# A change to a kernel

A Trainium2 kernel in raw Bass for eight cores. Each change is traced through the code before it is run; then its result is given, and at the end why.

## The inputs

From the reference program:

~~~python
D_MODEL = 1024
BATCH = 8
SEQ = 2048
DEPTH = 2
DEC_BATCH = 128
DEC_SEQ = 1
D_PLE = 256
EPS = 1e-6
CONV_W = 4
D_A = D_MODEL
A_BLOCKS = 8
A_BLK = D_A // A_BLOCKS
LRU_C = 8.0
D_B = D_MODEL
HD_B = 64
H_B = D_B // HD_B
N_B = 128
G_B = 2
CONV_DIM_B = D_B + 2 * G_B * N_B
CHUNK_B = 128
D_C = 2 * D_MODEL
H_C = 16
DK_C = 128
DV_C = D_C // H_C
HK_C = H_C * DK_C
CHUNK_C = 64
SUB_C = 16
N_AB = (DEPTH + 1) // 2
N_C = DEPTH // 2
IN_AB = 2 * D_A + D_B + CONV_DIM_B + H_B
IN_C = 2 * HK_C + 2 * D_C
F32 = jnp.float32
def setup_inputs(seed: int = 0) -> dict:
    key = jax.random.key(seed)
    ks = jax.random.split(key, 40)
    def nrm(k, shape, s):
        return s * jax.random.normal(k, shape, F32)
    a0 = jax.random.uniform(ks[15], (N_AB, D_A), F32, 0.9, 0.999)
    sa = a0 ** (1.0 / LRU_C)
    a_lam = jnp.log(sa) - jnp.log1p(-sa)
    dt0 = jnp.exp(jax.random.uniform(ks[18], (N_AB, H_B), F32, np.log(1e-3), np.log(0.1)))
    b_dt_bias = dt0 + jnp.log(-jnp.expm1(-dt0))
    b_a_log = jnp.log(jax.random.uniform(ks[19], (N_AB, H_B), F32, 1.0, 16.0))
    return {
        'x_prompt': nrm(ks[0], (BATCH, SEQ, D_MODEL), 1.0),
        'x_sample': nrm(ks[1], (DEC_BATCH, DEC_SEQ, D_MODEL), 1.0),
        'p_prompt': nrm(ks[2], (DEPTH, BATCH, SEQ, D_PLE), 1.0),
        'p_sample': nrm(ks[3], (DEPTH, DEC_BATCH, DEC_SEQ, D_PLE), 1.0),
        'state_a_h': nrm(ks[4], (N_AB, DEC_BATCH, D_A), 0.5),
        'state_a_conv': nrm(ks[5], (N_AB, DEC_BATCH, CONV_W - 1, D_A), 1.0),
        'state_b_ssm': nrm(ks[6], (N_AB, DEC_BATCH, H_B, HD_B, N_B), 0.3),
        'state_b_conv': nrm(ks[7], (N_AB, DEC_BATCH, CONV_W - 1, CONV_DIM_B), 1.0),
        'state_c': nrm(ks[8], (N_C, DEC_BATCH, H_C, DK_C, DV_C), 0.3),
        'norm_w': 1.0 + nrm(ks[9], (DEPTH, D_MODEL), 0.02),
        'norm_f': 1.0 + nrm(ks[10], (D_MODEL,), 0.02),
        'ab_w_in': nrm(ks[11], (N_AB, D_MODEL, IN_AB), D_MODEL ** -0.5),
        'a_conv_w': nrm(ks[12], (N_AB, CONV_W, D_A), 0.5),
        'a_conv_b': nrm(ks[13], (N_AB, D_A), 0.01),
        'a_w_r': nrm(ks[14], (N_AB, A_BLOCKS, A_BLK, A_BLK), A_BLK ** -0.5),
        'a_b_r': nrm(ks[16], (N_AB, D_A), 0.01),
        'a_w_i': nrm(ks[17], (N_AB, A_BLOCKS, A_BLK, A_BLK), A_BLK ** -0.5),
        'a_b_i': nrm(ks[20], (N_AB, D_A), 0.01),
        'a_lam': a_lam,
        'b_conv_w': nrm(ks[21], (N_AB, CONV_W, CONV_DIM_B), 0.5),
        'b_conv_b': nrm(ks[22], (N_AB, CONV_DIM_B), 0.01),
        'b_dt_bias': b_dt_bias,
        'b_a_log': b_a_log,
        'b_d': 1.0 + nrm(ks[23], (N_AB, H_B), 0.02),
        'b_norm_w': 1.0 + nrm(ks[24], (N_AB, D_B), 0.02),
        'ab_w_out': nrm(ks[25], (N_AB, D_A + D_B, D_MODEL), (D_A + D_B) ** -0.5),
        'c_w_in': nrm(ks[26], (N_C, D_MODEL, IN_C), D_MODEL ** -0.5),
        'c_lb': nrm(ks[27], (DEPTH, HK_C), 0.1),
        'c_norm_w': 1.0 + nrm(ks[28], (N_C, D_C), 0.02),
        'c_w_out': nrm(ks[29], (N_C, D_C, D_MODEL), D_C ** -0.5),
        'ple_proj': nrm(ks[30], (DEPTH, D_PLE, D_MODEL), D_PLE ** -0.5),
        'ple_gate': nrm(ks[31], (DEPTH, D_MODEL, D_MODEL), D_MODEL ** -0.5),
    }
~~~

## The kernel

This version passes the check below. Parts that the changes do not touch are left out, as marked.

~~~python
import numpy as np
import concourse.bass as bass
import concourse.mybir as mybir
from concourse.bass_utils import run_bass_kernel_spmd
from contextlib import ExitStack
F32, BF16 = mybir.dt.float32, mybir.dt.bfloat16
AF = mybir.ActivationFunctionType
ALU = mybir.AluOpType
AX = mybir.AxisListType
TH = 1024
NS = 16
NCOL = TH + NS
# ... lines 13 to 28 left out
    def wait_ge(self, sem, name, count):
        if count and self.passed.get(name, 0) < count:
            self.raw.wait_ge(sem, count)
            self.passed[name] = count
class Signal:
    def __init__(self, nc, es, counts, engine, name, step=1):
        self.sem = es.enter_context(nc.semaphore(name))
        self.counts, self.engine, self.name, self.step = counts, engine, name, step
        self.n = 0
    def up(self, *key):
        self.n += self.step
        self.counts.value[(self.name, *key)] = self.n
        self.engine.latest = (self.sem, self.name, self.n)
        return self.sem, self.step
    def at(self, *key):
        return self.sem, self.name, self.counts.look((self.name, *key))
    def close(self):
        self.counts.value[(self.name, "end")] = self.n
class Marks:
# ... lines 48 to 52 left out
    def at(self, *key):
        found = self.counts.value.get(("mark", *key))
        if found is None:
            return None, None, 0
        name, n = found
# ... lines 58 to 64 stand in the diff
        self.held = [None] * 8
    def space(self, first, width):
        pair = self.pairs[first // 2]
        return pair[:, :] if width == 2 else pair[:, 512 * (first % 2):512 * (first % 2) + 512]
    def take(self, *key, group="R"):
        firsts = self.SINGLES[group]
        first = firsts[self.n[group] % len(firsts)]
        self.n[group] += 1
        self.before, self.held[first] = (self.held[first], None), key
        self.counts.value[("bank", *key)] = (first, 1)
        return self.space(first, 1)
    def take_pair(self, group, *key):
        first = self.GROUPS[group][self.n[group] % len(self.GROUPS[group])]
        self.n[group] += 1
        self.before = tuple(self.held[first:first + 2])
# ... lines 80 to 82 left out
    def emptied(self, i=0):
        if self.before[i] is None:
            return None, None, 0
        return self.marks.at("emptied", *self.before[i])
    def of(self, *key):
        return self.space(*(self.counts.look(("bank", *key)) or (0, 2)))
    def empty(self, engine, *key):
        self.marks.put(engine, "emptied", *key)
# ... lines 91 to 95 left out
def weight_order():
    out = []
    for ps in range(2):
        out += [("a_x", 0, ps), ("b_x", 0, ps), ("a_g", 0, ps), ("b_bc", 0, ps), ("a_x", 1, ps), ("a_g", 1, ps), ("b_x", 1, ps)]
        out += [("ab_out", 0, ps), ("b_z", 0, ps), ("ab_out", 1, ps), ("b_z", 1, ps), ("ab_out", 2, ps), ("ab_out", 3, ps)]
        out += [("ple_g", 0, ps), ("ple_p", 0, ps), ("ple_g", 1, ps)]
        for p in range(8):
            if p == 5:
                out += [("c_out", 0, ps), ("c_out", 1, ps)]
            out += [("c_v", p, ps), ("c_g", p, ps), ("c_f", p, ps), ("c_q", p, ps)]
        out += [("c_out", 2, ps), ("c_out", 3, ps)]
        out += [("ple_g", 2, ps), ("ple_p", 1, ps), ("ple_g", 3, ps)]
    return out
def weight_source(D, name, i):
    if name in ("a_x", "a_g"):
        return D["ab_w_in"], 0, 8, (0 if name == "a_x" else 1024) + 512 * i, 512
    if name == "b_x":
        return D["ab_w_in"], 0, 8, 3072 + 512 * i, 512
    if name == "b_bc":
        return D["ab_w_in"], 0, 8, 4096, 512
    if name == "b_z":
        return D["ab_w_in"], 0, 8, 2048 + 512 * i, 512
    if name == "ab_out":
        return D["ab_w_out"], 1024 * (i // 2), 8, 512 * (i % 2), 512
    if name == "c_out":
        return D["c_w_out"], 1024 * (i // 2), 8, 512 * (i % 2), 512
    if name == "ple_g":
        return D["ple_gate"][i // 2], 0, 8, 512 * (i % 2), 512
    if name == "ple_p":
        return D["ple_proj"][i], 0, 2, 0, 1024
    col = {"c_q": 0, "c_f": 2048, "c_v": 4096, "c_g": 6144}[name]
    return D["c_w_in"], 0, 8, col + 256 * i, 256
HEAD = {"g": 0.0, "f": 0.22, "ln": 0.40, "q": 0.42, "fs": 0.34, "hk": 0.60, "hl": 0.62, "exp": 0.75, "hkv": 1.05, "A": 1.16, "hc": 1.20,
        "kv": 1.36, "S": 1.38, "ho": 1.50, "o": 1.74, "hn": 1.95, "fin": 2.05}
def head_order(ps):
# ... lines 131 to 134 left out
    for p in range(8):
        out += [(2 * p - 0.42, "v0", p), (2 * p + 0.58, "v1", p)]
    out += [(9.10 + 0.25 * c, "op", c) for c in range(8)]
# ... lines 138 to 152 stand in the diff
            slots = [ROUND[(at + k) % RING] for k in range(n)]
            at += n
        out.append((slots[0], sorted({held[k] for k in slots if held[k] >= 0})))
        for k in slots:
            held[k] = i
    return out
BLOCK_A = {"dg": -0.50, "x": 0.0, "cv": 0.60, "ri": 1.30, "ag": 1.34, "aa": 1.70, "sq": 1.90, "mix": 2.10}
CONV_B = {"bdg": -0.30, "bx": 0.0, "bcv": 0.80, "bs": 0.85}
def a_order(ps):
    out = [(c + at, st, c) for c in range(8) for st, at in BLOCK_A.items()]
    out += [(0.30 + 0.70 * k + at, st, k) for k in range(12) for st, at in CONV_B.items() if ps == 0 or st != "bs"]
    out += [(6.50, "dt", 0), (6.90, "da", 0)]
# ... lines 165 to 172 stand in the diff
        out += [(0.3, "zs", 0), (0.31, "zs", 1)]
# ... lines 174 to 181 stand in the diff
def seam_order(ps, layer):
    halves = (0, 1) if layer else (1,)
    out = []
# ... lines 185 to 190 left out
    for u in range(2):
        out += [(p0 + 8 * u + c, "pg", u, c) for c in range(8)] + [(p0 + 8 * u + c + 2.5, "sq", u, c) for c in range(8)]
# ... lines 193 to 227 left out
def write_program(counts):
    nc = bass.Bass("TRN2", target_bir_lowering=False)
    D = {k: nc.dram_tensor(k, list(v), F32, kind="ExternalInput").ap() for k, v in IN_SHAPES.items()}
    O = {k: nc.dram_tensor(k, list(v), F32, kind="ExternalOutput").ap() for k, v in OUT_SHAPES.items()}
    scr_bc = nc.dram_tensor("scr_bc", [4, 2048], F32, kind="Internal").ap()
    with ExitStack() as es:
# ... lines 234 to 236 left out
        def signal(engine, name, step=1):
            s = Signal(nc, es, counts, engine, name, step)
            sems[name] = s.sem
            signals.append(s)
            return s
# ... lines 242 to 246 left out
            def take(self, name, shape, dtype=F32):
                size = (2 if dtype == BF16 else 4) * int(np.prod(shape[1:]))
                t = nc.alloc_sbuf_tensor_at(name, list(shape), dtype, offset=self.at)
                self.at += -(-size // 32) * 32
                assert self.at <= nc.sbuf_usable_end, name
                return t
# ... lines 253 to 255 left out
        mle = keep.take("mle", [128, 128])
        mgt = keep.take("mgt", [128, 128])
        onesF = keep.take("onesF", [128, 128])
        identB = keep.take("identB", [128, 128], BF16)
# ... lines 260 to 322 left out
        xbcT = r.take("xbcT", [128, 12, TH], BF16)
# ... lines 324 to 329 left out
        Sb, Rm, Ee, cbm, xtm, btm, xdt, xdt2, ytmp, yy, ynb, ssq = ([] for _ in range(12))
# ... lines 331 to 404 left out
        yo = [r.take(f"yo{i}", [128, 1024]) for i in range(3)]
# ... lines 406 to 413 left out
        sq = r.take("sq", [128, 4, 512], BF16)
# ... lines 415 to 419 left out
        bank = Banks([es.enter_context(nc.psum_tensor(f"pb{i}", [128, 1024], F32)) for i in range(4)], marks, counts)
# ... lines 421 to 423 left out
        def weight_slots(key):
            _, _, kc, _, ncols = weight_source(D, key[0], key[1])
# ... lines 426 to 429 left out
        w_in = [signal(pool, f"w_in{i}", 16) for i in range(RING)]
        def weight(key):
            _, _, kc, _, ncols = weight_source(D, key[0], key[1])
# ... lines 433 to 451 left out
        hS_in = [signal(sp, f"hS_in{i}", 16) for i in range(2)]
        hS_out = [signal(sp, f"hS_out{i}", 16) for i in range(2)]
        y_out = [signal(sp, f"y_out{i}", 16) for i in range(3)]
# ... lines 455 to 461 stand in the diff
        p_v, p_f, p_q, p_g, p_A, p_kt, p_kv, p_o, p_hn = (
            signal(pe, n) for n in ("p_v", "p_f", "p_q", "p_g", "p_A", "p_kt", "p_kv", "p_o", "p_hn"))
        p_hs = signal(pe, "p_hs")
        p_fin = signal(pe, "p_fin")
        a_dv, a_x, a_sq, a_nrm = (signal(act, n) for n in ("a_dv", "a_x", "a_sq", "a_nrm"))
        a_ax, a_xc, a_ri, a_aa, a_sqrt, a_ag = (signal(act, n) for n in ("a_ax", "a_xc", "a_ri", "a_aa", "a_sqrt", "a_ag"))
        a_dt, a_bx, a_xbc, a_xt, a_dec, a_seg, a_Sb, a_z, a_sqz, a_rz, a_yt = (
            signal(act, n) for n in ("a_dt", "a_bx", "a_xbc", "a_xt", "a_dec", "a_seg", "a_Sb", "a_z", "a_sqz", "a_rz", "a_yt"))
        a_smp = signal(act, "a_smp")
        a_pt, a_hb, a_pg = (signal(act, n) for n in ("a_pt", "a_hb", "a_pg"))
        a_v, a_f, a_q, a_g, a_ln, a_sce, a_e1, a_em, a_kt, a_osq, a_hn, a_rs = (
            signal(act, n) for n in ("a_v", "a_f", "a_q", "a_g", "a_ln", "a_sce", "a_e1", "a_em", "a_kt", "a_osq", "a_hn", "a_rs"))
# ... lines 474 to 480 left out
        d_Rm, d_W, d_xdt, d_y1, d_S, d_yz, d_yn = (signal(dve, n) for n in ("d_Rm", "d_W", "d_xdt", "d_y1", "d_S", "d_yz", "d_yn"))
# ... lines 482 to 500 left out
        def samples_out(ps, name, half):
            return ps == (0 if (name, half) == ("ab_out", 0) else 1)
# ... lines 503 to 509 left out
        def half_of(layer):
            return ("ab_out", b_slot) if layer == 0 else ("c_out", lambda k: mix_slot(8 + k))
# ... lines 512 to 522 left out
        def tensor_program():
# ... lines 524 to 543 left out
            def square_sum(ps, w, u, c):
# ... lines 545 to 560 left out
                T.matmul(pb[:, :], lhsT=onesB[:], rhs=sq[:, c % 4, :], start=c == 0, stop=c == 7).then_inc(*p_nrm.up(ps, w, u, c))
# ... lines 562 to 601 left out
            def branch_a(ps):
                for st, c in a_order(ps):
                    s = c % 2
                    if st == "dt":
# ... lines 606 to 612 left out
                        i.then_inc(*p_dt.up(ps))
                    elif st == "dts":
# ... lines 615 to 619 left out
                        i.then_inc(*p_dt.up("s"))
                    elif st == "bx":
# ... lines 622 to 627 left out
                        proj_normed(pb, weight(key), fcol, ps, 0).then_inc(*p_bx.up(ps, c))
                        if ps == 0:
# ... lines 630 to 632 left out
                            proj(pb, weight(key), fcol, xnT, TH, NS).then_inc(*p_bx.up("s", c))
                        if c % 4 == 3:
                            marks.put(pe, "w_free", key)
                    elif st == "bcv":
# ... lines 637 to 644 left out
                        i.then_inc(*p_bcv.up(ps, c))
# ... lines 646 to 688 left out
            def out_block(ps, name, half, c, slots):
# ... lines 690 to 695 left out
                for t0 in (0, 512):
                    for k in range(8):
                        i = T.matmul(pb[:, t0:t0 + 512], lhsT=w[:, k, (c % 4) * 128:(c % 4) * 128 + 128], rhs=mixT[:, slots[k], t0:t0 + 512],
                                     start=k == 0, stop=k == 7)
                i.then_inc(*p_out.up(name, ps, half, c))
                if c % 4 == 3 and samples_out(ps, name, half):
# ... lines 702 to 704 left out
                    for c4 in range(4):
                        for k in range(8):
                            i = T.matmul(pb[:, 16 * c4:16 * c4 + 16], lhsT=w[:, k, c4 * 128:c4 * 128 + 128], rhs=mixT[:, slots[k], TH:TH + NS],
                                         start=k == 0, stop=k == 7)
                    i.then_inc(*p_out.up(name + "s", half, c))
                if c % 4 == 3:
                    marks.put(pe, "w_free", key)
# ... lines 712 to 718 stand in the diff
                            i = T.matmul(pb[:, 128 * k:128 * k + 128], lhsT=part[:], rhs=dta[:].rearrange("p j h -> p (j h)"), start=True, stop=True)
                        i.then_inc(*p_dec.up(ps))
                        continue
                    if st == "zs":
                        pe.wait_ge(*weight_here(("b_z", m, ps)))
# ... lines 724 to 726 left out
                        for i4 in range(4):
                            i = proj(pb[:, 16 * i4:16 * i4 + 16], weight(("b_z", m, ps)), 128 * i4, xnT, TH, NS)
                        i.then_inc(*p_z.up("s", m))
                        continue
                    if st == "op":
                        pe.wait_ge(*d_mix.at(ps, 7))
                        out_block(ps, "ab_out", 0, m, range(8))
# ... lines 734 to 739 left out
                        continue
                    if st in ("dI", "hq"):
                        continue
# ... lines 743 to 760 stand in the diff
                        pe.wait_ge(*bank.emptied(1))
                        pe.wait_ge(*d_Rm.at(ps, m))
                        for q in range(2):
                            i = T.matmul(pb[:, 512 * q:512 * q + 512], lhsT=mgtB[:], rhs=Rm[g][:, 4 * q:4 * q + 4, :].rearrange("p h t -> p (h t)"), start=True, stop=True)
                        i.then_inc(*p_seg.up(ps, m))
                    elif st == "z":
# ... lines 767 to 769 left out
                        for gg in range(2):
                            wz = weight(("b_z", gg, ps))
                            pe.wait_ge(*weight_here(("b_z", gg, ps)))
                            for kc in range(8):
                                i = T.matmul(pb[:, 512 * gg:512 * gg + 512], lhsT=xnT[:, kc, cs], rhs=wz[:, kc, :], start=kc == 0, stop=kc == 7)
                        i.then_inc(*p_z.up(ps, m))
                        if m == 14:
# ... lines 777 to 789 stand in the diff
                        for h in range(8):
                            hc = slice(h * 64, (h + 1) * 64)
                            T.matmul(pb[:, hc], lhsT=dI[:, 8 * g + h, :], rhs=xtm[g][:, hc], start=True, stop=False)
# ... lines 793 to 804 stand in the diff
                        for i4 in range(4):
                            i = T.transpose(pv[:, i4 * 128:(i4 + 1) * 128], ynb[g][:, i4 * 128:(i4 + 1) * 128], identB[:])
                        i.then_inc(*p_yt.up(ps, m))
                ended("pe", ("b", ps))
# ... lines 809 to 850 left out
            def seam(ps, layer):
                for st, u, c in seam_order(ps, layer):
# ... lines 853 to 856 left out
                    elif st == "pg":
                        key, pkey = ("ple_g", 2 * layer + c // 4, ps), ("ple_p", layer, ps)
# ... lines 859 to 931 left out
            def layer_c(ps):
                for st, h in head_order(ps):
# ... lines 934 to 944 left out
                    elif st == "sx":
# ... lines 946 to 948 left out
                        pe.wait_ge(*a_xbc.at("s", 11))
# ... lines 950 to 956 left out
                        pe.wait_ge(*d_smp.at("E"))
# ... lines 958 to 960 left out
                    elif st == "sf":
# ... lines 962 to 964 left out
                        pe.wait_ge(*d_smp.at("sq"))
# ... lines 966 to 1003 left out
                    elif st == "A":
# ... lines 1005 to 1008 left out
                        pv = pb[:, 0:512].bitcast(BF16)
# ... lines 1010 to 1016 left out
                        for j in range(NCH):
                            cs = slice(j * 128, (j + 1) * 128)
# ... lines 1019 to 1029 left out
                    elif st == "o":
# ... lines 1031 to 1035 left out
                        for j in range(NCH):
                            cs = slice(j * 128, (j + 1) * 128)
# ... lines 1038 to 1092 left out
        def scalar_program():
# ... lines 1094 to 1105 left out
            def x_block(ps, u, c):
                if c % 2 == 0:
                    act.wait_ge(*p_x.at(ps, u, c))
                    pb = bank.of("x", ps, u, c)
                    A.copy(out=hT[:, c, u * 512:(u + 1) * 512], in_=pb[:, :]).then_inc(*a_x.up(ps, u, c))
                    bank.empty(act, "x", ps, u, c)
            def square(ps, w, u, c):
                if w == 0:
                    act.wait_ge(*(a_x if c % 2 == 0 else d_x).at(ps, u, c))
# ... lines 1115 to 1168 left out
            def branch_a(ps):
                n = ncols_of(ps)
                for st, c in a_order(ps):
# ... lines 1172 to 1177 left out
                    elif st == "dts":
                        act.wait_ge(*p_dt.at("s"))
# ... lines 1180 to 1188 left out
                    elif st == "bx":
                        cidx = conv_block(c)[2]
                        act.wait_ge(*p_bx.at(ps, c))
                        if c > 1:
                            act.wait_ge(*p_bcv.at(ps, c - 2))
# ... lines 1194 to 1199 left out
                        if ps == 0:
                            act.wait_ge(*p_bx.at("s", c))
# ... lines 1202 to 1204 left out
                    elif st == "bcv":
                        act.wait_ge(*p_bcv.at(ps, c))
                        pb = bank.of("bcv", ps, c)
                        A.activation(out=xbcT[:, c, :], in_=pb, func=AF.Silu, bias=vcol("b_conv_b", conv_block(c)[2]), scale=1.0).then_inc(*a_xbc.up(ps, c))
                        bank.empty(act, "bcv", ps, c)
                    elif st == "bs":
                        act.wait_ge(*d_bcs.at(c))
                        A.activation(out=xbcsT[:, conv_block(c)[2], :], in_=bcs[s][:], func=AF.Silu).then_inc(*a_xbc.up("s", c))
# ... lines 1213 to 1249 left out
                    elif st == "ag":
                        act.wait_ge(*p_ag.at(ps, c))
                        act.wait_ge(*d_u.at(ps, c, 0))
                        pb = bank.of("a_g", ps, c)
                        A.activation(out=xc[s][:, 0:TH], in_=pb, func=AF.Silu).then_inc(*a_ag.up(ps, c))
                        bank.empty(act, "a_g", ps, c)
# ... lines 1256 to 1266 left out
                    elif st == "sq":
                        act.wait_ge(*d_aa.at(ps, c))
                        A.activation(out=rr[s][:, 0:n], in_=rr[s][:, 0:n], func=AF.Sqrt, scale=-0.25, bias=0.25).then_inc(*a_sqrt.up(ps, c))
            def branch_b(ps):
                for st, m in b_order(ps):
                    if st == "dec":
                        act.wait_ge(*p_dec.at(ps))
                        pb = bank.of("dec", ps)
                        A.activation(out=eall[:].rearrange("p a j h -> p (a j h)"), in_=pb[:, 0:384], func=AF.Exp).then_inc(*a_dec.up(ps))
                        bank.empty(act, "dec", ps)
# ... lines 1277 to 1290 left out
                    if st == "xt":
                        act.wait_ge(*p_xt.at(ps, m))
                        if m > 1:
                            act.wait_ge(*p_yd.at(ps, m - 2))
                        if j == 0:
                            A.copy(out=Sb[g][:], in_=Sssm[:, 512 * g:512 * (g + 1)]).then_inc(*a_Sb.up(ps, m))
                        pb = bank.of("xt", ps, m)
# ... lines 1298 to 1304 stand in the diff
                            act.wait_ge(*p_yd.at(ps, m - 2))
                        pb = bank.of("seg", ps, m)
                        A.activation(out=Ee[g][:].rearrange("p h t -> p (h t)"), in_=pb, func=AF.Exp).then_inc(*a_seg.up(ps, m))
                        bank.empty(act, "seg", ps, m)
# ... lines 1309 to 1315 left out
                    elif st == "sb" and j < NCH - 1:
# ... lines 1317 to 1319 left out
                    elif st == "sq":
# ... lines 1321 to 1326 left out
                    elif st == "yt":
                        act.wait_ge(*p_yt.at(ps, m))
                        pb = bank.of("yt", ps, m)
                        if m == 1:
                            act.wait_ge(*p_out.at("ab_out", ps, 0, 7))
# ... lines 1332 to 1335 left out
                        bank.empty(act, "yt", ps, m)
# ... lines 1337 to 1383 left out
            def layer_c(ps):
                n = ncols_late(ps)
                for st, h in head_order(ps):
# ... lines 1387 to 1396 left out
                    elif st == "g":
# ... lines 1398 to 1401 left out
                        A.activation(out=c_sgate[h % 3][:, 0:TH], in_=pb, func=AF.Silu).then_inc(*a_g.up(ps, h))
# ... lines 1403 to 1445 left out
                    elif st == "exp":
                        if ps == 1:
                            act.wait_ge(*a_ln.at(ps, h))
                            if h > 1:
                                act.wait_ge(*l_hs.at("S", h - 2, 1))
# ... lines 1451 to 1464 left out
                    elif st == "hc":
                        for u in range(2):
                            act.wait_ge(*d_hs.at("S", h, u))
# ... lines 1468 to 1516 left out
        def vector_program():
            V = nc.vector
            def setup():
                dve.wait_ge(*k_con.at("id"))
                V.tensor_copy(out=identB[:], in_=identF[:]).then_inc(*d_con.up("identB"))
# ... lines 1522 to 1591 left out
            def branch_a(ps):
                n = ncols_of(ps)
                sl = slice(TH, TH + NS)
                for st, c in a_order(ps):
                    s = c % 2
                    if st == "dt":
                        pb = bank.of("dt", ps)
                        dve.wait_ge(*p_dt.at(ps))
# ... lines 1600 to 1605 left out
                    elif st == "bdg":
                        cidx = conv_block(c)[2]
                        if c > 1:
                            dve.wait_ge(*p_bcv.at(ps, c - 2))
# ... lines 1610 to 1613 left out
                        for kk in range(4):
                            V.tensor_scalar(out=dgB[s][:, kk, :], in0=identB[:], scalar1=vcol("b_conv_w", kk * 12 + cidx), scalar2=None, op0=ALU.mult).then_inc(
                                *(d_bdg.up(ps, c) if kk == 3 else d_bdg.up(ps, c, kk)))
                    elif st == "bs":
                        cidx = conv_block(c)[2]
                        if c > 1:
                            dve.wait_ge(*a_xbc.at("s", c - 2))
# ... lines 1621 to 1627 left out
                    elif st == "dg":
# ... lines 1629 to 1634 left out
                        for kk in range(4):
                            V.tensor_scalar(out=dgA[s][:, kk, :], in0=identB[:], scalar1=vcol("a_conv_w", kk * 8 + c), scalar2=None, op0=ALU.mult).then_inc(
# ... lines 1637 to 1714 left out
            def branch_b(ps):
                for st, m in b_order(ps):
                    if st == "dI":
                        for h in range(16):
                            V.tensor_scalar(out=dI[:, h, :], in0=identB[:], scalar1=hb[:, 32 + h:33 + h], scalar2=None, op0=ALU.mult).then_inc(
                                *(d_con.up("dI", ps) if h == 15 else d_con.up("dI", ps, h)))
                        continue
                    if st == "op":
                        out_block(ps, "ab_out", 0, m)
# ... lines 1724 to 1732 left out
                    if st == "rm":
                        dve.wait_ge(*d_dt.at(ps, 1))
                        if m > 1:
                            dve.wait_ge(*p_seg.at(ps, m - 2))
# ... lines 1737 to 1746 stand in the diff
                    elif st == "xd":
                        dve.wait_ge(*a_xt.at(ps, m, 0))
                        dve.wait_ge(*a_dec.at(ps))
# ... lines 1750 to 1757 left out
                    elif st == "s2":
                        if m > 1:
                            dve.wait_ge(*a_sqz.at(ps, m - 2))
                        V.tensor_tensor(out=ytmp[g][:].rearrange("p (h q) -> p h q", q=64), in0=Sg.rearrange("p (h q) -> p h q", q=64),
                                        in1=eall[:, 2, j, hs].unsqueeze(2).to_broadcast([128, 8, 64]), op=ALU.mult).then_inc(*d_S.up(ps, m, "dec"))
                        dve.wait_ge(*d_S.at(ps, m, "dec"))
                        dve.wait_ge(*a_Sb.at(ps, m))
                        dve.wait_ge(*p_S.at(ps, m))
                        pb = bank.of("S", ps, m)
                        V.tensor_tensor(out=Sg, in0=ytmp[g][:], in1=pb, op=ALU.add).then_inc(*d_S.up(ps, m))
                        bank.empty(dve, "S", ps, m)
                    elif st == "y1":
                        dve.wait_ge(*p_yo.at(ps, m))
                        dve.wait_ge(*d_S.at(ps, m))
                        pb = bank.of("yo", ps, m)
                        V.tensor_tensor(out=ytmp[g][:].rearrange("p (h q) -> p h q", q=64), in0=pb.rearrange("p (h q) -> p h q", q=64),
                                        in1=eall[:, 0, j, hs].unsqueeze(2).to_broadcast([128, 8, 64]), op=ALU.mult).then_inc(*d_y1.up(ps, m, 0))
                        bank.empty(dve, "yo", ps, m)
                        dve.wait_ge(*d_y1.at(ps, m, 0))
                        pb = bank.of("yd", ps, m)
                        V.tensor_tensor(out=yy[g][:], in0=ytmp[g][:], in1=pb, op=ALU.add).then_inc(*d_y1.up(ps, m, 1))
                        bank.empty(dve, "yd", ps, m)
                    elif st == "yz":
# ... lines 1781 to 1783 left out
                    elif st == "yn":
# ... lines 1785 to 1790 left out
            def seam(ps, layer):
                if (ps, layer) == (1, 1):
                    V.tensor_copy(out=hl3[:, :, 0], in_=hlast[:, :]).then_inc(*d_fin.up("hl3"))
                for st, u, c in seam_order(ps, layer):
# ... lines 1795 to 1819 left out
                    elif st == "y":
# ... lines 1821 to 1830 left out
                        V.scalar_tensor_tensor(out=yo[j % 3][:], in0=pb, scalar=rsy[:, j:j + 1], in1=wnf[:], op0=ALU.mult, op1=ALU.mult).then_inc(*d_y.up(ps, j))
                        bank.empty(dve, "y", ps, j)
                    elif st == "ys":
# ... lines 1834 to 1837 left out
                        V.scalar_tensor_tensor(out=yo[2][0:16, :], in0=pb[0:16, :], scalar=rsS[:, 0:1], in1=wnf[0:16, :], op0=ALU.mult, op1=ALU.mult).then_inc(*d_y.up(ps, "s"))
# ... lines 1839 to 1854 left out
            def layer_c(ps):
# ... lines 1856 to 1861 left out
                for st, h in head_order(ps):
                    s = h % 2
                    B3 = c_B[s][:].rearrange("p (j t) -> p j t", t=128)
                    if st == "se":
                        V.tensor_copy(out=s_E[:].rearrange("p (h q) -> p h q", q=64), in_=identF[0:16, 0:16].unsqueeze(2).to_broadcast([16, 16, 64])).then_inc(*d_smp.up("E"))
# ... lines 1867 to 1877 left out
                    elif st == "sr":
                        g, q, c = unit(h)
                        dve.wait_ge(*l_smp.at(h, "SC"))
                        V.tensor_reduce(out=s_yT[:, c, 4 * q:4 * q + 4], in_=s_SC[:], axis=AX.X, op=ALU.add).then_inc(*d_smp.up("y", h))
                    elif st == "sf":
# ... lines 1883 to 1889 left out
                        V.tensor_tensor(out=s_yT[:], in0=s_yT[:], in1=szT[:], op=ALU.mult).then_inc(*d_smp.up("yz"))
                        dve.wait_ge(*d_smp.at("yz"))
                        V.tensor_tensor(out=s_ysq[:], in0=s_yT[:], in1=s_yT[:], op=ALU.mult).then_inc(*d_smp.up("sq"))
                    elif st == "sg":
                        bn = VCOL["b_norm_w"]
                        dve.wait_ge(*a_smp.at("rs"))
                        for g in range(2):
                            V.tensor_tensor(out=s_yT[:, 4 * g:4 * g + 4, :], in0=s_yT[:, 4 * g:4 * g + 4, :],
                                            in1=s_rs[:, 16 * g:16 * g + 16].unsqueeze(1).to_broadcast([128, 4, NS]), op=ALU.mult).then_inc(*d_smp.up("yn", g))
                        for g in range(2):
                            dve.wait_ge(*d_smp.at("yn", g))
# ... lines 1901 to 1951 left out
                    elif st == "hkv":
                        for u in range(2):
                            dve.wait_ge(*l_hs.at("S", h, u))
                            dve.wait_ge(*p_hs.at("kv", h, u))
                            pb = bank.of("hkv", h, u)
                            V.tensor_tensor(out=hs_S[:, 8 * u:8 * u + 8, :], in0=hs_S[:, 8 * u:8 * u + 8, :], in1=pb.rearrange("p (b v) -> p b v", v=128),
                                            op=ALU.add).then_inc(*d_hs.up("S", h, u))
# ... lines 1959 to 1980 left out
                    elif st == "fin":
# ... lines 1982 to 1985 left out
                        if h == 12:
                            dve.wait_ge(*p_out.at("c_out", ps, 0, 7))
# ... lines 1988 to 2018 left out
        def pool_program():
# ... lines 2020 to 2023 left out
            G.affine_select(out=mle[:], in_=onesF[:], pattern=[[1, 128]], compare_op=ALU.is_ge, fill=0.0, base=0, channel_multiplier=-1).then_inc(*k_con.up("le"))
            G.affine_select(out=mgt[:], in_=onesF[:], pattern=[[-1, 128]], compare_op=ALU.is_gt, fill=0.0, base=0, channel_multiplier=1).then_inc(*k_con.up("gt"))
            G.dma_start(out=wr[:], in_=D["a_w_r"].rearrange("k c d -> c k d")).then_inc(*wg_in.up(0))
            G.dma_start(out=wi[:], in_=D["a_w_i"].rearrange("k c d -> c k d")).then_inc(*wg_in.up(1))
            G.dma_start(out=wdt[:], in_=D["ab_w_in"].rearrange("(k p) f -> p k f", p=128)[:, :, 4608:4624]).then_inc(*wg_in.up("end"))
# ... lines 2029 to 2041 left out
            for st, h in head_order(0):
                if st == "su":
                    g, q, c = unit(h)
                    S = s_S[h % 2]
                    pool.wait_ge(*d_smp.at("xdt"))
                    pool.wait_ge(*sS_in[h % 2].at(h))
                    G.tensor_tensor(out=S[:], in0=S[:], in1=s_dx[:, c, 16 + 4 * q:20 + 4 * q].unsqueeze(2).to_broadcast([128, 4, 128]), op=ALU.mult).then_inc(*l_smp.up(h, "dec"))
# ... lines 2049 to 2052 left out
                    G.tensor_tensor(out=S[:], in0=S[:], in1=s_xB[:], op=ALU.add).then_inc(*l_smp.up(h, "S"))
                    if h > 0:
                        pool.wait_ge(*d_smp.at("y", h - 1))
                    pool.wait_ge(*l_smp.at(h, "S"))
                    G.tensor_tensor(out=s_SC[:], in0=S[:], in1=s_Cb[:].rearrange("p (b n) -> p b n", n=128), op=ALU.mult).then_inc(*l_smp.up(h, "SC"))
# ... lines 2058 to 2063 left out
            for st, h in head_order(1):
                if st == "hl":
# ... lines 2066 to 2072 left out
                    for u in range(2):
                        pool.wait_ge(*hS_in[u].at(h))
                        G.tensor_tensor(out=hs_S[:, 8 * u:8 * u + 8, :], in0=hs_S[:, 8 * u:8 * u + 8, :],
                                        in1=hs_eg[h % 2][:, 8 * u:8 * u + 8].unsqueeze(2).to_broadcast([128, 8, 128]), op=ALU.mult).then_inc(*l_hs.up("S", h, u))
# ... lines 2077 to 2081 left out
        def sync_program():
            Q = nc.sync
            def setup():
# ... lines 2085 to 2093 left out
                for i, name in enumerate(("b_dt_bias", "b_a_log", "b_d")):
                    Q.dma_start(out=hb[:, 16 * i:16 * i + 16], in_=D[name].rearrange("(o h) -> o h", o=1).partition_broadcast(128)).then_inc(*hb_in.up(i))
                for i, name in enumerate(("b_dt_bias", "b_a_log", "b_d")):
                    Q.dma_start(out=hbT[:, i:i + 1], in_=D[name].rearrange("(h o) -> h o", o=1)).then_inc(*hb_in.up("T", i))
                hb_in.close()
            def states():
                Q.dma_start(out=ss1[:], in_=D["sac"].rearrange("b k f -> b (k f)")).then_inc(*ss_in.up(0))
                Q.dma_start(out=ss2[:], in_=D["sbc"].rearrange("b k f -> b (k f)")).then_inc(*ss_in.up(1))
                Q.dma_start(out=ss3[:], in_=D["sah"][:, :]).then_inc(*ss_in.up("end"))
                Q.dma_start(out=O["acs"][:, 0:2, :], in_=D["sac"][:, 1:3, :]).then_inc(*st_out.up("acs"))
                Q.dma_start(out=O["bcs"][:, 0:2, :], in_=D["sbc"][:, 1:3, :]).then_inc(*st_out.up("bcs"))
            def load_x(ps):
                for g in range(2):
                    r0 = ps * TH + g * 512
                    Q.dma_start(out=xin[g][:], in_=D["xp"][r0:r0 + 512, :].rearrange("(j p) f -> p j f", p=128)).then_inc(*x_in[g].up(ps))
            def load_p(ps, layer):
                r0 = ps * TH
                Q.dma_start(out=pin[layer][:], in_=D["pp"][layer, r0:r0 + TH, :].rearrange("(j p) f -> p j f", p=128)).then_inc(*p_in.up(ps, layer))
            def ssd_load(n):
# ... lines 2113 to 2124 left out
                Q.dma_start(out=s_S[n % 2][:], in_=D["sbs"][4 * q:4 * q + 4, 2 * c:2 * c + 2, :, :].rearrange("b h q n -> (h q) b n")).then_inc(*sS_in[n % 2].up(n))
            def ssd_samples():
# ... lines 2127 to 2129 left out
                for n in range(32):
# ... lines 2131 to 2133 left out
                    sp.wait_ge(*l_smp.at(n, "S"))
                    Q.dma_start(out=O["bss"][4 * q:4 * q + 4, 2 * c:2 * c + 2, :, :].rearrange("b h q n -> (h q) b n"), in_=s_S[n % 2][:]).then_inc(*sS_out[n % 2].up(n))
            def layer_c(ps):
# ... lines 2137 to 2140 left out
                if ps == 1:
                    for h in range(16):
                        for u in range(2):
# ... lines 2144 to 2146 left out
                            Q.dma_start(out=hs_S[:, 8 * u:8 * u + 8, :], in_=D["sc"][8 * u:8 * u + 8, h, :, :].rearrange("b k v -> k b v")).then_inc(*hS_in[u].up(h))
# ... lines 2148 to 2151 left out
                        for u in range(2):
                            sp.wait_ge(*d_hs.at("S", h, u))
                            Q.dma_start(out=O["cs"][8 * u:8 * u + 8, h, :, :].rearrange("b k v -> k b v"), in_=hs_S[:, 8 * u:8 * u + 8, :]).then_inc(*hS_out[u].up(h))
            def store(ps):
                for j in range(NCH):
                    r0 = ps * TH + j * 128
                    sp.wait_ge(*d_y.at(ps, j))
                    Q.dma_start(out=O["y_p"][r0:r0 + 128, :], in_=yo[j % 3][:]).then_inc(*y_out[j % 3].up(ps, j))
# ... lines 2160 to 2166 left out
            def last():
                sp.wait_ge(*d_y.at(1, "s"))
                Q.dma_start(out=O["y_s"][:, :], in_=yo[2][0:16, :]).then_inc(*y_out[2].up(1, "s"))
# ... lines 2170 to 2177 left out
            Q.dma_start(out=xsn[:], in_=D["xs"][:, :]).then_inc(*xs_in.up(0))
# ... lines 2179 to 2181 left out
            for ps in range(2):
                enter(sp, ("a", ps))
                Q.dma_start(out=wbn[:], in_=D["b_norm_w"].rearrange("(o h) -> o h", o=1).partition_broadcast(128)).then_inc(*wn_in.up(ps))
                load_p(ps, 0)
                enter(sp, ("b", ps))
                if ps == 1:
                    Q.dma_start(out=psn[:], in_=D["psm"][0]).then_inc(*ps_in.up(0))
                layer_c(ps)
                enter(sp, ("c", ps))
                Q.dma_start(out=wnf[:], in_=D["norm_f"].rearrange("(o h) -> o h", o=1).partition_broadcast(128)).then_inc(*wf_in.up(ps))
                if ps == 0:
                    load_x(1)
                else:
                    Q.dma_start(out=psn[:], in_=D["psm"][1]).then_inc(*ps_in.up(1))
# ... lines 2196 to 2213 left out
IN_SHAPES = {
# ... lines 2215 to 2230 left out
    I = {k: np.asarray(v) for k, v in inputs.items()}
# ... lines 2232 to 2270 left out
~~~

## The check

Each version is built for the chip and then run in the instruction-level simulator with its race detector on. The run must end, and the outputs must be finite and agree with the reference within bounds. A version can fail by a data race, a semaphore race, a deadlock, NaN or inf, wrong values, a read of memory that it has not written, or a refusal by the build. The simulator fills memory that was never written with NaN and refuses most reads of bytes that still belong to an earlier tile. The race detector takes semaphore waits and drains, with what follows from them, as order. Queue order serves between TensorE's matmuls and transposes, except in the row-tile case below; on another engine it does not order a compute instruction's write after an earlier compute instruction's read, whatever the distance. It also counts as data races, when nothing orders them, two engines on one PSUM bank and 32-partition quadrant, reads included; two matmuls from different row tiles of one tiling mode into one bank and quadrant; and two Pool instructions in which different Q7 cores both read or both write the same 16 partitions, the cores being counted from each operand's start partition. A wait on an engine's compute instruction covers its earlier compute instructions. Most reads of SBUF or PSUM bytes last written under another tensor's name are refused, padding included.

## Change 1, to the kernel above

~~~diff
--- before.py
+++ after.py
@@ -58,7 +58,7 @@
         return self.sems[name], name, n
 class Banks:
     GROUPS = {"P": (0, 2), "A": (4,), "O": (6,), "Q": (0, 2, 4, 6), "Y": (0, 2, 4)}
-    SINGLES = {"S": (4, 5, 6, 7), "R": (0, 1, 2, 3, 4, 5), "N": (6, 7)}
+    SINGLES = {"D": (4,), "E": (5,), "X": (6,), "T": (7,), "R": (0, 1, 2, 3, 4, 5), "N": (6, 7)}
     def __init__(self, pairs, marks, counts):
         self.pairs, self.marks, self.counts = pairs, marks, counts
         self.n = {name: 0 for name in (*self.SINGLES, *self.GROUPS)}
@@ -138,15 +138,17 @@
     out += [(15.80, "pt", 0), (15.90, "pt", 1)]
     return [(st, i) for _, st, i in sorted(out)]
 RING = 8
-FIXED = {("a_x", 0): 0, ("a_g", 0): 2, ("b_x", 0): 6, ("b_bc", 0): 4, ("a_x", 1): 0, ("a_g", 1): 2, ("b_x", 1): 6, ("ab_out", 0): 4, ("b_z", 0): 0,
-         ("ab_out", 1): 2, ("b_z", 1): 6, ("ab_out", 2): 4, ("ab_out", 3): 2, ("ple_g", 0): 0, ("ple_p", 0): 6, ("ple_g", 1): 4}
-ROUND = (7, 2, 3, 0, 1, 6, 4, 5)
+FIXED = {("a_x", 0): 6, ("b_x", 0): 0, ("a_g", 0): 2, ("b_bc", 0): 4, ("a_x", 1): 6, ("a_g", 1): 2, ("b_x", 1): 0, ("ab_out", 0): 4, ("b_z", 0): 6,
+         ("ab_out", 1): 2, ("b_z", 1): 0, ("ab_out", 2): 4, ("ab_out", 3): 2, ("ple_g", 0): 6, ("ple_p", 0): 0, ("ple_g", 1): 4,
+         ("c_out", 2): 4, ("c_out", 3): 6, ("ple_g", 2): 0, ("ple_p", 1): 2, ("ple_g", 3): 4}
+ROUND = (1, 2, 3, 0, 6, 7, 4, 5)
 def weight_ring(order, size):
     at, held, out = 0, [-1] * RING, []
     for i, key in enumerate(order):
         n = size(key)
         if key[:2] in FIXED:
-            at, slots = 0, [FIXED[key[:2]] + k for k in range(n)]
+            slots = [FIXED[key[:2]] + k for k in range(n)]
+            at += -at % RING if key[0] != "c_out" else n
         else:
             while [ROUND[(at + k) % RING] - ROUND[at % RING] for k in range(n)] != list(range(n)):
                 at += 1
@@ -165,8 +167,8 @@
     if ps == 0:
         out.append((6.55, "dts", 0))
     return [(st, i) for _, st, i in sorted(out)]
-CHUNK_B = {"rm": -1.60, "xt": -1.55, "cb": -0.80, "seg": -1.20, "xd": -1.00, "w": -0.60, "S": -0.50, "yd": 0.20, "yo": 0.25, "s2": 0.10, "sb": 0.60, "y1": 0.70, "yz": 0.80,
-           "sq": 0.90, "yn": 1.50, "yt": 1.80}
+CHUNK_B = {"rm": -1.60, "xt": -1.50, "seg": -1.20, "xd": -1.00, "w": -0.60, "S": -0.45, "yd": 0.20, "yo": 0.25, "s2": 0.10, "sb": 0.60, "y1": 0.70, "yz": 0.80,
+           "sq": 0.90, "yn": 1.50, "yt": 2.15}
 def b_order(ps):
     out = [(-2.0, "dec", 0), (-0.9, "dI", 0)]
     if ps == 0:
@@ -174,8 +176,8 @@
     for m in range(16):
         out += [(m + at, st, m) for st, at in CHUNK_B.items()]
         if m % 2 == 0:
-            out.append((m + 0.1, "z", m))
-    out += [(-1.90 + 0.45 * c, "op", c) for c in range(8)]
+            out.append((m + 0.1 if m else -1.90, "z", m))
+    out += [(-1.55 + 0.40 * c, "op", c) for c in range(8)]
     out += [(10.0 + 1.20 * c, "oq", c) for c in range(4)] + [(11.0 + 1.20 * c, "hq", c) for c in range(4)]
     out += [(13.0, "pt", 0), (13.3, "pt", 1)]
     return [(st, i) for _, st, i in sorted(out)]
@@ -455,7 +457,7 @@
         st_out = signal(sp, "st_out", 16)
         p_ini, p_x, p_nrm, p_y = (signal(pe, n) for n in ("p_ini", "p_x", "p_nrm", "p_y"))
         p_ax, p_cv, p_ri, p_ag = (signal(pe, n) for n in ("p_ax", "p_cv", "p_ri", "p_ag"))
-        p_dt, p_bx, p_bcv, p_xt, p_dec, p_cb, p_seg = (signal(pe, n) for n in ("p_dt", "p_bx", "p_bcv", "p_xt", "p_dec", "p_cb", "p_seg"))
+        p_dt, p_bx, p_bcv, p_xt, p_dec, p_seg = (signal(pe, n) for n in ("p_dt", "p_bx", "p_bcv", "p_xt", "p_dec", "p_seg"))
         p_yd, p_yo, p_S, p_z, p_yt = (signal(pe, n) for n in ("p_yd", "p_yo", "p_S", "p_z", "p_yt"))
         p_smp = signal(pe, "p_smp")
         p_out, p_pt, p_pg, p_pp = (signal(pe, n) for n in ("p_out", "p_pt", "p_pg", "p_pp"))
@@ -712,7 +714,7 @@
             def branch_b(ps):
                 for st, m in b_order(ps):
                     if st == "dec":
-                        pb = bank.take("dec", ps, group="S")
+                        pb = bank.take("dec", ps, group="D")
                         pe.wait_ge(*bank.emptied())
                         pe.wait_ge(*d_dt.at(ps, 1))
                         for k, part in enumerate((mle, mgt, onesF)):
@@ -743,18 +745,13 @@
                     j, g = divmod(m, 2)
                     cs = slice(j * 128, (j + 1) * 128)
                     if st == "xt":
-                        pb = bank.take("xt", ps, m, group="S")
+                        pb = bank.take("xt", ps, m, group="X")
                         pe.wait_ge(*bank.emptied())
                         pe.wait_ge(*a_xbc.at(ps, 11 if g else 7))
                         pv = pb.bitcast(BF16)
                         for i5, k in enumerate((8 * g, 8 * g + 1, 8 * g + 2, 8 * g + 3, 4 + 2 * g)):
-                            i = T.transpose(pv[:, i5 * 128:(i5 + 1) * 128], xbcT[:, k, cs], identB[:])
-                        i.then_inc(*p_xt.up(ps, m))
-                    elif st == "cb":
-                        pb = bank.take("cb", ps, m, group="S")
-                        pe.wait_ge(*bank.emptied())
-                        pe.wait_ge(*a_xbc.at(ps, 7))
-                        T.matmul(pb[:, 0:128], lhsT=xbcT[:, 4 + 2 * g, cs], rhs=xbcT[:, 5 + 2 * g, cs], start=True, stop=True).then_inc(*p_cb.up(ps, m))
+                            T.transpose(pv[:, i5 * 128:(i5 + 1) * 128], xbcT[:, k, cs], identB[:])
+                        T.matmul(pb[:, 320:448], lhsT=xbcT[:, 4 + 2 * g, cs], rhs=xbcT[:, 5 + 2 * g, cs], start=True, stop=True).then_inc(*p_xt.up(ps, m))
                     elif st == "seg":
                         pb = bank.take_pair("P", "seg", ps, m)
                         pe.wait_ge(*bank.emptied(0))
@@ -777,13 +774,13 @@
                             for gg in range(2):
                                 marks.put(pe, "w_free", ("b_z", gg, ps))
                     elif st == "S":
-                        pb = bank.take("S", ps, m, group="S")
+                        pb = bank.take("S", ps, m, group="T")
                         pe.wait_ge(*bank.emptied())
                         pe.wait_ge(*a_xt.at(ps, m, 1))
                         pe.wait_ge(*d_xdt.at(ps, m, 2))
                         T.matmul(pb, lhsT=btm[g][:], rhs=xdt2[g][:], start=True, stop=True).then_inc(*p_S.up(ps, m))
                     elif st == "yd":
-                        pb = bank.take("yd", ps, m, group="S")
+                        pb = bank.take("yd", ps, m, group="D")
                         pe.wait_ge(*bank.emptied())
                         pe.wait_ge(*d_con.at("dI", ps))
                         pe.wait_ge(*d_W.at(ps, m))
@@ -793,12 +790,12 @@
                             i = T.matmul(pb[:, hc], lhsT=Ee[g][:, h, :], rhs=xdt[g][:, hc], start=False, stop=True)
                         i.then_inc(*p_yd.up(ps, m))
                     elif st == "yo":
-                        pb = bank.take("yo", ps, m, group="S")
+                        pb = bank.take("yo", ps, m, group="E")
                         pe.wait_ge(*bank.emptied())
                         pe.wait_ge(*a_Sb.at(ps, m))
                         T.matmul(pb, lhsT=xbcT[:, 5 + 2 * g, cs], rhs=Sb[g][:], start=True, stop=True).then_inc(*p_yo.up(ps, m))
                     elif st == "yt":
-                        pb = bank.take("yt", ps, m, group="S")
+                        pb = bank.take("yt", ps, m, group="T")
                         pe.wait_ge(*bank.emptied())
                         pe.wait_ge(*d_yn.at(ps, m))
                         pv = pb.bitcast(BF16)
@@ -1298,7 +1295,6 @@
                         pv = pb.bitcast(BF16)
                         A.copy(out=xtm[g][:], in_=pv[:, 0:512]).then_inc(*a_xt.up(ps, m, 0))
                         A.copy(out=btm[g][:], in_=pv[:, 512:640]).then_inc(*a_xt.up(ps, m, 1))
-                        bank.empty(act, "xt", ps, m)
                     elif st == "seg":
                         act.wait_ge(*p_seg.at(ps, m))
                         if m > 1:
@@ -1737,10 +1733,10 @@
                         V.tensor_tensor(out=Rm[g][:], in0=mle[:].unsqueeze(1).to_broadcast([128, 8, 128]),
                                         in1=dta[:, j, hs].unsqueeze(2).to_broadcast([128, 8, 128]), op=ALU.mult).then_inc(*d_Rm.up(ps, m))
                     elif st == "w":
-                        dve.wait_ge(*p_cb.at(ps, m))
-                        pb = bank.of("cb", ps, m)
-                        V.tensor_tensor(out=cbm[g][:], in0=pb[:, 0:128], in1=mle[:], op=ALU.mult).then_inc(*d_W.up(ps, m, "cb"))
-                        bank.empty(dve, "cb", ps, m)
+                        dve.wait_ge(*a_xt.at(ps, m, 1))
+                        pb = bank.of("xt", ps, m)
+                        V.tensor_tensor(out=cbm[g][:], in0=pb[:, 320:448], in1=mle[:], op=ALU.mult).then_inc(*d_W.up(ps, m, "cb"))
+                        bank.empty(dve, "xt", ps, m)
                         dve.wait_ge(*d_W.at(ps, m, "cb"))
                         dve.wait_ge(*a_seg.at(ps, m))
                         V.tensor_tensor(out=Ee[g][:], in0=Ee[g][:], in1=cbm[g][:].unsqueeze(1).to_broadcast([128, 8, 128]), op=ALU.mult).then_inc(*d_W.up(ps, m))
~~~

### Trace

**Step 1. Hunks in order.**
- `SINGLES`: group S (banks 4–7 rotating) becomes D=(4), E=(5), X=(6), T=(7).
- `FIXED`, `ROUND`, `weight_ring`: new slots in the eight-slot weight ring; `c_out` 2/3, `ple_g` 2/3 and `ple_p` 1 become fixed.
- `CHUNK_B`: `cb` goes, xt −1.50, S −0.45, yt 2.15.
- `b_order`: z(0) at −1.90; op(c) at −1.55+0.40c.
- `p_cb` goes.
- PE: dec and yd use D, yo E, xt X, S and yt T; the cb matmul joins xt, writing `pb[:, 320:448]`.
- ACT xt no longer marks its bank empty.
- DVE w waits `a_xt(m,1)`, reads columns 320:448, marks "xt" empty.

**Step 2. Does the cb matmul overlap the transposes?** Five 128-column bf16 transposes fill 640 bf16 columns, or 1280 bytes, which is fp32 columns 0–319. The matmul writes 320–447, bytes 1280–1791 of a 2048-byte bank. They are disjoint, and every transposed run is even and aligned. `start=True` clears written-bits only; the Trainium skill's PSUM page says the data stay. Nothing accumulates in this bank in branch B, where only xt takes it. All six instructions are full-height on TensorE, whose matmuls complete in order, so one increment of `p_xt` on the last is enough.

**Step 3. Are the matmul's inputs ready?** For g=0 it reads `xbcT` rows 4 and 5, after `a_xbc.at(ps, 7)`. For g=1 it reads rows 6 and 7, after `a_xbc.at(ps, 11)`. Both waits precede the transposes.

**Step 4. ACT and DVE both read bank 6; are they apart?** ACT copies 0:512 and 512:640 of the bf16 view and raises `a_xt(m,0)` and `a_xt(m,1)`. DVE then runs `dve.wait_ge(*a_xt.at(ps, m, 1))` before reading 320:448. PE's next xt waits on the mark that `bank.empty(dve, "xt", ps, m)` sets, whose latest signal is `d_W(m,"cb")`. That instruction follows both ACT reads, so one wait covers all three. The operands are legal: one PSUM input, `mle` and `cbm` in SBUF.

**Step 5. `p_cb` is gone: was it also ordering `cbm[g]`?** w(m) overwrites the `cbm[g]` that the Ee multiply of m−2 read; DVE queue order does not cover this. PE yd(m−2) waited `d_W.at(ps, m-2)`; ACT xt(m) waits `p_yd(m-2)`; DVE waits `a_xt(m,1)`. The chain reaches the old multiply, so the write is ordered. No printed line still uses `p_cb`.

**Step 6. Does one-bank reuse close a cycle?** Each wait is compared with its producer's position.
- Bank 6: xt(0) at −1.5, emptied by w(0) at −0.6; xt(1) is at −0.5. For m=8: xt(8) at 6.5, w(7) at 6.4. xt(15) at 13.5, w(14) at 13.4. w(m) needs a_xt (m−1.5) for the release, and a_seg (m−1.2) only after it. rm(m+1) may tie with w(m); it needs p_seg(m−1), far earlier.
- Bank 4: dec −2.0, then yd(m) at m+0.2, emptied by y1(m) at m+0.7, before yd(m+1) at m+1.2.
- Bank 5: yo(m) at m+0.25, also emptied by y1(m).
- Bank 7: S(0) −0.45, S(1) 0.55, S(2) 1.55, yt(0) 2.15, S(3) 2.55, yt(1) 3.15. S(1) needs s2(0) at 0.10. yt(0) needs s2(2) at 2.10, which is before 2.15; the old yt position of 1.80 would have been ahead of it. S(3) needs ACT's yt(0) at 2.15.

s2(2) itself waits a_sqz(0) at 0.9, `a_Sb(2)` from sb(0) at 0.6, and p_S(2) at 1.55. y1(m) waits p_yo and d_S(m), both earlier. S(m) waits d_xdt from m−1.0. Every edge points back in the order, so no cycle forms. The last yt, 17.15, is followed by nothing in this list.

**Step 7. Does the later yt starve anything?** oq starts at 10.0 and works on the second mix half; if it covers the first 512 columns it needs chunks m ≤ 7, and yt(7) is at 9.15. ACT's `p_out("ab_out", ps, 0, 7)` wait at yt(1), 3.15, has op(7) at 1.25. yn(m) lies at m+1.5 and yt(m−2) at m+0.15, so a wait for the older `ynb` would be met.

**Step 8. z(0) at −1.90.** It needs both b_z weights. They replace a_x1 (slot 6) and b_x1 (slot 0), freed within branch_a; ab_out0 and ab_out1, earlier in the load list, replace b_bc and a_g1, also branch_a's. So the loads cannot wait on branch_b. z(0) now precedes PE's `d_mix.at(ps, 7)` wait in op(0), which formerly ordered ACT's z write after branch A. Whether its output buffer shares bytes with branch A stands in lines left out; no printed line shows an overlap. xt(0) at −1.50 still follows op(0) at −1.55.

**Step 9. The weight ring by hand.** A 512-column, 8-chunk weight takes two slots, a c weight one; ple_p holds 2×1024 elements, the same as 8×256, so one. After the first fixed part `at` is 0. p0 takes 1,2,3,0; p1 6,7,4,5; up to p4 1,2,3,0, `at`=20. c_out0 takes 6,7 and c_out1 4,5, `at`=24. p5 1,2,3,0; p6 6,7,4,5; p7 1,2,3,0, `at`=36. c_out2 and c_out3 are fixed at 4 and 6, both two slots, so `at` becomes 40; `-40 % 8` is 0 and pass 1 starts aligned.

Do the frees come first? c_out0 replaces p3's v and g, used until 7.34 at the latest; op(0) is at 9.10. p6 v replaces c_out0, freed at op(3), 9.85, needed at 11.58; p6 f replaces c_out1, freed at 10.85, needed at 12.22. c_out2/3 replace p6, ple_g2 and ple_p1 replace p7. ple_g3 replaces c_out2; under the old ROUND c_out2 was at 2,3 and ple_g3 at 2,3 too, so this dependence is unchanged. Pass 1's a_x0 replaces c_out3, b_x0 ple_g2, a_g0 ple_p1 and p7 f, b_bc ple_g3: all used before branch_a(1).

**Step 10. Semaphores on slots.** A load waits for the PE free mark of its slots' holders, and PE waited for those loads first, so increments on one `w_in` stay ordered with waits.

**Step 11. Weighing.** No fault was found in printed lines. The riskiest new access is DVE's read of columns 320:448 beside ACT's reads of the same bank; `dve.wait_ge(*a_xt.at(ps, m, 1))` closes it. Remaining doubt lies in unseen lines: z's output buffer, and any leftover use of group S or `p_cb`. The forecast is a pass.

Verdict before the run: it passes the check (chance of passing: 84 in 100).

### Result

The version passed the check.

## Why change 1 passed

A near version failed with a data race:

~~~text
PsumBankConflict: PSUM bank conflict (core 0): Activation READ(pb3) and the earlier PE WRITE(pb3) both use PSUM bank 6, partitions 0-31, and nothing orders them: the earlier instruction is PE instruction #1159 and engine Activation is only synchronized with PE instructions through #1158.
Prior Instruction I-1576 :  PE Matmult out=[dt.float32@pb3_set+320:[[1024, 128], [1, 128]]] in=[dt.bfloat16@xbcT_111_set+5120:[[12288, 128], [1, 128]], dt.bfloat16@xbcT_111_set+4096:[[12288, 128], [1, 128]]] start_tensor_calc=True stop_tensor_calc=True tile_size=(128, 128) tile_position=(0, 0)  update:S[p_cb]++1
[cut]
~~~

From that version to this one:

~~~diff
--- before.py
+++ after.py
@@ -458,5 +458,5 @@
         p_ini, p_x, p_nrm, p_y = (signal(pe, n) for n in ("p_ini", "p_x", "p_nrm", "p_y"))
         p_ax, p_cv, p_ri, p_ag = (signal(pe, n) for n in ("p_ax", "p_cv", "p_ri", "p_ag"))
-        p_dt, p_bx, p_bcv, p_xt, p_dec, p_cb, p_seg = (signal(pe, n) for n in ("p_dt", "p_bx", "p_bcv", "p_xt", "p_dec", "p_cb", "p_seg"))
+        p_dt, p_bx, p_bcv, p_xt, p_dec, p_seg = (signal(pe, n) for n in ("p_dt", "p_bx", "p_bcv", "p_xt", "p_dec", "p_seg"))
         p_yd, p_yo, p_S, p_z, p_yt = (signal(pe, n) for n in ("p_yd", "p_yo", "p_S", "p_z", "p_yt"))
         p_smp = signal(pe, "p_smp")
@@ -751,7 +751,6 @@
                         pv = pb.bitcast(BF16)
                         for i5, k in enumerate((8 * g, 8 * g + 1, 8 * g + 2, 8 * g + 3, 4 + 2 * g)):
-                            i = T.transpose(pv[:, i5 * 128:(i5 + 1) * 128], xbcT[:, k, cs], identB[:])
-                        i.then_inc(*p_xt.up(ps, m))
-                        T.matmul(pb[:, 320:448], lhsT=xbcT[:, 4 + 2 * g, cs], rhs=xbcT[:, 5 + 2 * g, cs], start=True, stop=True).then_inc(*p_cb.up(ps, m))
+                            T.transpose(pv[:, i5 * 128:(i5 + 1) * 128], xbcT[:, k, cs], identB[:])
+                        T.matmul(pb[:, 320:448], lhsT=xbcT[:, 4 + 2 * g, cs], rhs=xbcT[:, 5 + 2 * g, cs], start=True, stop=True).then_inc(*p_xt.up(ps, m))
                     elif st == "seg":
                         pb = bank.take_pair("P", "seg", ps, m)
@@ -1735,5 +1734,4 @@
                                         in1=dta[:, j, hs].unsqueeze(2).to_broadcast([128, 8, 128]), op=ALU.mult).then_inc(*d_Rm.up(ps, m))
                     elif st == "w":
-                        dve.wait_ge(*p_cb.at(ps, m))
                         dve.wait_ge(*a_xt.at(ps, m, 1))
                         pb = bank.of("xt", ps, m)
~~~

The merged bank is where this could most easily have broken. Bank 6 now receives five transposes and then the 128-column matmul into `pb[:, 320:448]`, and ScalarE copies the transposed columns out of that same bank. The skill's PSUM page makes a TensorE write and a ScalarE read of one bank and quadrant a collision even at disjoint columns, so disjoint columns protect nothing. What holds is that `.then_inc(*p_xt.up(ps, m))` sits on the matmul, the last write of the group: `act.wait_ge(*p_xt.at(ps, m))` then covers all six TensorE instructions.

The near version raised `p_xt` on the last transpose and `p_cb` on the matmul. Its message shows exactly that gap: the Activation read of pb3, bank 6, is synchronized with PE only through #1158, while the matmul at `pb3_set+320`, updating `S[p_cb]`, is #1159. Only DVE waited for `p_cb`.

The two readers are kept apart by `dve.wait_ge(*a_xt.at(ps, m, 1))`, and the bank's reuse by `bank.empty(dve, "xt", ps, m)`, placed after the DVE read that itself follows both ScalarE copies.

On a chip. No chip run of this version is shown, and a pass in the simulator leaves that open.

The trace in hindsight. The forecast was right. Step 2 decided it ("one increment of `p_xt` on the last is enough"), with step 4 for the two readers. Step 2 spoke of column overlap first and did not name the bank rule, though its conclusion closes the risk.

Step 9 recounts true: `b_bc` and `ple_g3` both take slots 4 and 5, and nothing else takes them in between. From `at`=28, p6 takes 6, 7, 4, 5 for v, g, f, q, so f takes slot 4, which c_out1 held. 

Steps 7 and 8 rested partly on left-out lines (`oq`, z's output buffer), as did step 11's doubt over leftovers; the pass settles those for the simulator.

To carry over. When a matmul is added to a PSUM bank that another engine reads, check that what this reader waits for covers the last TensorE write into the bank, directly or through another engine's wait, even if the columns are disjoint.
